# A change to a kernel

A Trainium2 kernel in raw Bass. Each change is traced through the code before it is run; then its result is given, and at the end why.

## The inputs

From the reference program:

~~~python
D_MODEL = 1024
BATCH = 1
SEQ = 256
DEPTH = 1
DEC_BATCH = 8
DEC_SEQ = 4
PAST_LEN = 256
PAGE_SIZE = 128
HEAD_DIM = 64
H_A = 8
HKV_A = 1
G_A = H_A // HKV_A
H_IDX = 8
D_IDX = 64
TOPK_A_MAX = 256
H_B = 8
HKV_B = 2
G_B = H_B // HKV_B
MOBA_BLOCK = 256
TOPK_B = 3
D_FF = 2752
ROPE_THETA = 10000.0
EPS = 1e-6
Q_BLOCK = 128
W_QA = H_A * HEAD_DIM
W_KA = HKV_A * HEAD_DIM
W_VA = HKV_A * HEAD_DIM
W_QI = H_IDX * D_IDX
W_KI = D_IDX
W_WI = H_IDX
W_QB = H_B * HEAD_DIM
W_KB = HKV_B * HEAD_DIM
W_VB = HKV_B * HEAD_DIM
N_IN = W_QA + W_KA + W_VA + W_QI + W_KI + W_WI + W_QB + W_KB + W_VB + 2 * D_MODEL
kernel_name = "hybrid_dsa_moba_macaron_step"
_drawn_inputs = setup_inputs
def setup_inputs(seed: int = 0) -> dict:
    key = jax.random.key(seed)
    ks = jax.random.split(key, 32)
    n_pages = PAST_LEN // PAGE_SIZE
    n_used = DEC_BATCH * n_pages
    n_pool = n_used + n_used // 4
    def nrm(k, shape, scale=1.0):
        return jax.random.normal(k, shape, jnp.float32) * scale
    def gain(k, shape):
        return 1.0 + 0.01 * jax.random.normal(k, shape, jnp.float32)
    page_table = jax.random.permutation(ks[7], n_pool)[:n_used].reshape(DEC_BATCH, n_pages).astype(jnp.int32)
    return {
        "x_prompt": nrm(ks[0], (BATCH, SEQ, D_MODEL)),
        "x_sample": nrm(ks[1], (DEC_BATCH, DEC_SEQ, D_MODEL)),
        "cache_k_a": nrm(ks[2], (DEPTH, n_pool, PAGE_SIZE, HKV_A, HEAD_DIM)),
        "cache_v_a": nrm(ks[3], (DEPTH, n_pool, PAGE_SIZE, HKV_A, HEAD_DIM)),
        "cache_kidx_a": nrm(ks[4], (DEPTH, n_pool, PAGE_SIZE, D_IDX)),
        "cache_k_b": nrm(ks[5], (DEPTH, n_pool, PAGE_SIZE, HKV_B, HEAD_DIM)),
        "cache_v_b": nrm(ks[6], (DEPTH, n_pool, PAGE_SIZE, HKV_B, HEAD_DIM)),
        "page_table": page_table,
        "ffn1_norm": gain(ks[8], (DEPTH, D_MODEL)),
        "ffn1_w_in": nrm(ks[9], (DEPTH, D_MODEL, 2 * D_FF), D_MODEL ** -0.5),
        "ffn1_w_out": nrm(ks[10], (DEPTH, D_FF, D_MODEL), D_FF ** -0.5),
        "mix_norm": gain(ks[11], (DEPTH, D_MODEL)),
        "w_in": nrm(ks[12], (DEPTH, D_MODEL, N_IN), D_MODEL ** -0.5),
        "q_norm_a": gain(ks[13], (DEPTH, HEAD_DIM)),
        "k_norm_a": gain(ks[14], (DEPTH, HEAD_DIM)),
        "q_norm_b": gain(ks[15], (DEPTH, HEAD_DIM)),
        "k_norm_b": gain(ks[16], (DEPTH, HEAD_DIM)),
        "gate_bias": nrm(ks[17], (DEPTH, 2 * D_MODEL), 0.01),
        "w_up_a": nrm(ks[18], (DEPTH, H_A * HEAD_DIM, D_MODEL), (H_A * HEAD_DIM) ** -0.5),
        "w_up_b": nrm(ks[19], (DEPTH, H_B * HEAD_DIM, D_MODEL), (H_B * HEAD_DIM) ** -0.5),
        "w_out": nrm(ks[20], (DEPTH, D_MODEL, D_MODEL), D_MODEL ** -0.5),
        "ffn2_norm": gain(ks[21], (DEPTH, D_MODEL)),
        "ffn2_w_in": nrm(ks[22], (DEPTH, D_MODEL, 2 * D_FF), D_MODEL ** -0.5),
        "ffn2_w_out": nrm(ks[23], (DEPTH, D_FF, D_MODEL), D_FF ** -0.5),
    }
def setup_inputs(seed=0):
    import zlib
    import numpy as np
    out = dict(_drawn_inputs(seed))
    spreads = {}
    factors = {'ffn1_norm': 7.722,
     'mix_norm': 4.898,
     'q_norm_a': 52.953,
     'k_norm_a': 32.371,
     'q_norm_b': 56.998,
     'k_norm_b': 22.032,
     'gate_bias': 64.0,
     'ffn2_norm': 42.088}
    for name, (base, spread) in spreads.items():
        noise = np.random.default_rng([zlib.crc32(name.encode()), seed]).standard_normal(out[name].shape)
        drawn = base * np.exp(spread * noise) if base else spread * noise
        out[name] = __import__('jax').numpy.asarray(drawn.astype(out[name].dtype))
    for name, factor in factors.items():
        out[name] = (out[name] * factor).astype(out[name].dtype)
    return out
~~~

## The kernel

This version passes the check below. Parts that the changes do not touch are left out, as marked.

~~~python
from contextlib import ExitStack
import numpy as np
import concourse.bass as bass
from concourse import mybir
F32 = mybir.dt.float32
F32R = mybir.dt.float32r
BF16 = mybir.dt.bfloat16
I32 = mybir.dt.int32
ALU = mybir.AluOpType
ACT = mybir.ActivationFunctionType
AX = mybir.AxisListType.X
P = 128
EPS = 1e-6
ROPE_THETA = 10000.0
NEG = -float(2.0 ** 100)
TAKEN = -3.0e38
TAKEN_LIMIT = -2.0e38
NP_TOK, N_SEQ, N_NEW = 256, 8, 4
NS_TOK = N_SEQ * N_NEW
N = NP_TOK + NS_TOK
PAST = 256
PAGE = 128
NPG = PAST // PAGE
HD = 64
HEADS = 8
TOPK_PROMPT = NP_TOK // 4
TOPK_SAMPLE = (PAST + N_NEW) // 4
NK_S = PAST + NS_TOK
D = 1024
KB = D // P
DFF = 2752
FB = -(-DFF // P)
FTAIL = DFF - (FB - 1) * P
TC = 256
NR, NU = 3, 4
AHEAD = NU
C_ID, C_SWAP, C_BLK, C_ONE = 0, P, 2 * P, 3 * P
C_COS, C_SIN = 4 * P, 4 * P + N
C_CAUSAL = C_SIN + N
C_MASKS = C_CAUSAL + 2 * P
C_EXP = C_MASKS + NK_S
C_EXPT = C_EXP + 2 * P
C_HSEL = C_EXPT + 2 * NS_TOK
C_ALL = C_HSEL + HEADS
def shape_constants():
# ... lines 46 to 48 left out
    pos = np.concatenate([np.arange(NP_TOK), np.tile(PAST + np.arange(N_NEW), N_SEQ)]).astype(np.float32)
    ang = (pos[None, :] * inv[:, None]).astype(np.float32)
    c[:, C_COS:C_COS + N] = np.tile(np.cos(ang), (4, 1))
    c[:, C_SIN:C_SIN + N] = np.tile(np.concatenate([-np.sin(ang), np.sin(ang)]), (2, 1))
# ... lines 53 to 93 left out
    def one(*cols):
        tiles.append([(0, P, 0, KB, a, w, "w_in", 0, s) for a, w, s in cols])
    ffn(1)
    first["P"] = len(tiles), len(units)
# ... lines 98 to 136 left out
U_QI, U_KA, U_KI, U_KB, U_VB, U_VW, U_QB, U_QA, U_GATE, U_END = 0, 4, 5, 6, 7, 8, 9, 13, 17, 33
NORMED = [U_KA, U_KB] + list(range(U_QB, U_QA + 4))
LAST_QUERY = {U_KB: 0, U_QB + 3: 1, U_QA + 3: 2}
ROTATED = [u for u in range(U_GATE) if u not in (U_VB, U_VW)]
GAIN_OF = {U_KA: 41, U_KB: 43} | {u: 42 for u in range(U_QB, U_QB + 4)} | {u: 40 for u in range(U_QA, U_QA + 4)}
GAIN_ROWS = 44
IDX, MOBA, DSA = 0, 1, 2
N_STEPS = 24
STEPS_OF_SLOT = {12 + i: [2 * i, 2 * i + 1] for i in range(4)} | {u: [u - 9] for u in range(17, U_END)}
KEY_SLOTS = {u: (2 * u - 2, 2 * u - 1) for u in range(1, 7)}
TOK_SLOT = 11
ROT_DELAY = 3
CHORE_SLOT, CHORES_PER_SLOT = 18, 3
def step_kind(m):
    kind, a = divmod(m, 8)
    return (kind, 1, a) if a < 4 else (kind, 0, a - 4) if a < 6 else (kind, 2, a - 6)
def step_heads(form, i):
    return (i // 2, [2 * (i % 2), 2 * (i % 2) + 1], 2 * P) if form == 1 else (i, [0, 1, 2, 3], P)
def out_group(m):
    kind, form, i = step_kind(m)
    g = (kind - 1) * 3 + {1: 0, 0: 1, 2: 2}[form]
    return g, i == {1: 3, 0: 1, 2: 1}[form]
def build(nc, a, o):
# ... lines 160 to 168 left out
    with ctx:
        sems = {}
        def sem(name):
            sems[name] = ctx.enter_context(nc.semaphore(name))
            return sems[name]
        here = [-(-nc.sbuf_base // 128) * 128]
        def sb(name, shape, dt=F32, at=None):
            size = int(np.prod(shape[1:])) * (2 if dt == BF16 else 4)
            where = here[0] if at is None else at
            t = nc.alloc_sbuf_tensor_at(name, shape, dt, offset=where)
            if at is None:
                here[0] += -(-size // 32) * 32
            return t, where
        def new(name, shape, dt=F32):
            return sb(name, shape, dt)[0]
# ... lines 184 to 198 left out
        ahi, _ = sb("ahi", [P, 4, N], F32R, at=blk(4))
        alo, _ = sb("alo", [P, 4, N], F32R, at=blk(16))
        gates, _ = sb("gates", [P, 16, N], at=blk(20))
# ... lines 202 to 206 left out
        ytok, _ = sb("ytok", [P, 3, D], at=at_kt)
        mhi, _ = sb("mhi", [P, KB, N], F32R, at=blk(36))
        mlo, _ = sb("mlo", [P, KB, N], F32R, at=at_kt)
        va_pg = new("va_pg", [P, N_SEQ * NPG, HD])
        vb_pg = new("vb_pg", [P, N_SEQ * NPG, P])
# ... lines 212 to 238 left out
        sel_s = new("sel_s", [NS_TOK, NK_S], BF16)
        nmax = new("nmax", [P, 4 * N_STEPS])
        rsum = new("rsum", [P, 4 * N_STEPS])
        rinv = new("rinv", [P, 4 * N_STEPS])
        wi_p = new("wi_p", [P, 2, HEADS])
        wsel = new("wsel", [P, 2, HEADS])
        wcol = new("wcol", [P, 2])
        wexp = new("wexp", [P, 2, NS_TOK])
        assert here[0] <= nc.sbuf_usable_end and end_kraw <= nc.sbuf_usable_end, (here, end_kraw, nc.sbuf_usable_end)
        ps = [ctx.enter_context(nc.psum_tensor(f"ps{i}", [P, 512], F32)) for i in range(8)]
        zloc = ([qi[:, i, :] for i in range(4)] + [kv[:, i, :] for i in range(5)]
                + [qb[:, i, :] for i in range(4)] + [qa[:, i, :] for i in range(4)])
        KT_OF = {IDX: 0, MOBA: 1, DSA: 2}
        Q_OF = {IDX: qi, MOBA: qb, DSA: qa}
        K_OF = {IDX: kv[:, 1, :], MOBA: kv[:, 2, :], DSA: kv[:, 0, :]}
        c_ = lambda at, n, rows_=P: cst[0:rows_, at:at + n]
        raw_in = [sem(f"raw_in{i}") for i in range(NR)]
        up_b_done, gated, x_rest_in = sem("up_b_done"), sem("gated"), sem("x_rest_in")
        (const_in, consts_in, x_in, rows_in, ptab_in, pages_in, out_done, gains_T, gains_ready, scaled_gains, masks_ready,
         xT_done, x_ready, squares_ready, ms_done, root_ready, rstd_ready, scaled, n_hi, n_lo,
         w_hi, w_lo, unit_done, gate_scaled, up_scaled, silu_done, pair_free, prod_ready, h_hi, h_lo, down_evac, keysT_done, keysT_act, keysT_dve,
         z_ready, zsq_ready, zg_ready, zms_done, zroot_ready, zrstd_ready, zn_ready, swapped, rot_ready, rot_cos, z_final, tok_T, tok_ready, wexp_ps, wexp_ready,
         qz_ready, qz_zero, logits_done, max_done, soft_done, idx_acc, score_ps, score_ready, sel_ready, rinv_ready,
         probs_ready, probsT_done, probsT_ready, pv_done, out_hi, out_lo, va2_ready, sig_ready, m_scaled, m_hi, m_lo,
         o_evac, yT_done, y_ready, dve_chain, act_chain, pool_chain, wi_ready) = [sem(s) for s in (
             "const_in consts_in x_in rows_in ptab_in pages_in out_done gains_T gains_ready scaled_gains masks_ready "
             "xT_done x_ready squares_ready ms_done root_ready rstd_ready scaled n_hi n_lo "
             "w_hi w_lo unit_done gate_scaled up_scaled silu_done pair_free prod_ready h_hi h_lo down_evac keysT_done keysT_act keysT_dve "
             "z_ready zsq_ready zg_ready zms_done zroot_ready zrstd_ready zn_ready swapped rot_ready rot_cos z_final tok_T tok_ready wexp_ps wexp_ready "
             "qz_ready qz_zero logits_done max_done soft_done idx_acc score_ps score_ready sel_ready rinv_ready "
             "probs_ready probsT_done probsT_ready pv_done out_hi out_lo va2_ready sig_ready m_scaled m_hi m_lo "
             "o_evac yT_done y_ready dve_chain act_chain pool_chain wi_ready").split()]
        LOOP_TILES, LOOP_UNITS, LOOP_PAIRS = 6, 12, 6
        G_LOOPS = FB // 2 // 3
        G_HEAD = 2
        D_LOOPS = D // TC // 2
        FIRST_SPLITS = {1: (0,), 5: (1,), 8: (2, 3)}
        MS_AFTER = (2, 1)
        MS_BANK = (7, 0, 7)
        BANKS_FREE = 3
        DOWN_FREE = 3
        UP_B_BANK = (7, 6, 2, 3)
        KEYS_BANK = (3, 0)
        def landed_per_turn(n):
            return landed[n + LOOP_TILES] - landed[n]
        def keys_of(g):
            return kt[:, g // 4, :, :].rearrange("p b k -> p (b k)")[:, (g % 4) * 512:(g % 4 + 1) * 512]
        def index_among(u, those):
            return those.index(u)
        def sample_columns(ap, kind, s):
            order = "p (b s m t) -> p s m b t" if kind == MOBA else "p (b m s t) -> p s m b t"
            return ap.rearrange(order, b=N_SEQ, m=4, s=2, t=N_NEW)[:, s]
        def z_bank(u):
            return (6, 7, 1, 2)[u] if u < 4 else 6 + u % 2
        def last_of_bank(u):
            return u - 2 if u >= 6 else u - 4
        def out_views(t, bank, kind, form):
            if form < 2:
                return [(t[:, :, form * P:(form + 1) * P], bank[:, :].rearrange("p (m q) -> p m q", m=4))]
            halves = [slice(s * HD, (s + 1) * HD) for s in range(2)]
            return [(t[h, :, NP_TOK:N].rearrange("p m (b t) -> p m b t", t=N_NEW),
                     sample_columns(bank[h, 0:2 * P], kind, s)) for s, h in enumerate(halves)]
        block = ctx.enter_context(nc.Block())
        @block.sync
        def _(sp):
# ... lines 304 to 318 left out
            sp.dma_start(xtok[0:NS_TOK, 2, :], a["x_sample"].rearrange("b t d -> (b t) d")).then_inc(x_in, 16)
            for cols, x_part_in in ((slice(0, D // 2), x_in), (slice(D // 2, D), x_rest_in)):
                sp.dma_start(xtok[:, 0:2, cols], a["x_prompt"].rearrange("b (t p) d -> p (b t) d", p=P)[:, :, cols])\
                    .then_inc(x_part_in, 16)
# ... lines 323 to 345 left out
        def _(pool):
            pool_ops = [0]
            def squares(r, ready, base):
                n = pool_ops[0]
                for k in range(KB + 1):
                    if k < KB:
# ... lines 352 to 354 left out
                        dst = sq_block[k % 2] if k else ssq
                        nc.gpsimd.tensor_tensor(dst, x[:, k, :], x[:, k, :], ALU.mult).then_inc(pool_chain, 1)
                    if k >= 2:
                        pool.wait_ge(pool_chain, n + 2 * k - 2)
# ... lines 359 to 380 left out
            def sample_queries(kind):
                if kind == IDX:
                    pool.wait_ge(keysT_done, 12)
                    nc.gpsimd.memset(qz[:], 0.0).then_inc(qz_zero, 1)
                    pool.wait_ge(qz_zero, 1)
                for s in range(2):
                    half = slice(s * HD, (s + 1) * HD)
                    dst = sample_columns(qz[half, kind, :], kind, s)
                    src = Q_OF[kind][half, :, NP_TOK:N].rearrange("p m (b t) -> p m b t", t=N_NEW)
                    nc.gpsimd.tensor_copy(dst, src).then_inc(qz_ready, 1)
                    pool.wait_ge(qz_ready, 2 * kind + s + 1)
            def weigh(m):
                kind, form, i = step_kind(m)
                nh, w = {1: (2, 2 * P), 0: (4, P), 2: (1, NK_S)}[form]
                pool.wait_ge(rinv_ready, m - 7)
                pool.wait_ge(soft_done, m + 1)
                pv = probs[:, m % 2, 0:nh * w].rearrange("p (h k) -> p h k", h=nh)
                r = rinv[:, 4 * m:4 * m + nh].unsqueeze(2).to_broadcast([P, nh, w])
                nc.gpsimd.tensor_tensor(pv, pv, r, ALU.mult).then_inc(probs_ready, 1)
            for u in range(U_END):
                if u - 1 != NORMED[-1]:
# ... lines 402 to 404 left out
                if u - ROT_DELAY in ROTATED:
                    i = index_among(u - ROT_DELAY, ROTATED)
                    z = zloc[u - ROT_DELAY]
                    pool.wait_ge(swapped, i + 1)
                    nc.gpsimd.tensor_tensor(z, z, c_(C_COS, N), ALU.mult).then_inc(rot_cos, 1)
                    pool.wait_ge(rot_cos, i + 1)
                    pool.wait_ge(rot_ready, i + 1)
                    nc.gpsimd.tensor_tensor(z, z, rot_tmp[:, i % 2, :], ALU.add).then_inc(z_final, 1)
                    if u - ROT_DELAY in LAST_QUERY:
                        pool.wait_ge(z_final, i + 1)
# ... lines 415 to 418 left out
                if u - 1 in NORMED:
                    i = index_among(u - 1, NORMED)
                    pool.wait_ge(zg_ready, i + 1)
                    pool.wait_ge(zrstd_ready, i + 1)
                    nc.gpsimd.tensor_tensor(zloc[u - 1], zloc[u - 1], roots[:, i % 2, :], ALU.mult).then_inc(zn_ready, 1)
                if u == TOK_SLOT:
                    pool.wait_ge(tok_ready, 3)
# ... lines 426 to 430 left out
        def _(act):
            act.dma_start(cst[:, 0:P], a["constants"][:, 0:P]).then_inc(const_in, 16)
            act.dma_start(rows[:], a["gain_rows"]).then_inc(rows_in, 16)
            def split_hi(v, it=0):
                n, c0, w, nk = units[v]
                step = 0 if isinstance(it, int) else landed_per_turn(n)
                act.wait_ge(raw_in[n % NR], landed[n] + step * it)
                if v >= NU:
                    act.wait_ge(unit_done, v - NU + 1 + LOOP_UNITS * it)
                nc.scalar.activation(whi[:, v % NU, 0:nk, 0:w], raw[:, n % NR, 0:nk, c0:c0 + w], ACT.Copy)\
                    .then_inc(w_hi, 1)
            preloads = [0]
            def preload(function):
                c = 5 + preloads[0]
                preloads[0] += 1
                nc.scalar.activation(eps_col[:, c:c + 1], eps_col[:, 0:1], function)
            def root(r):
                act.wait_ge(ms_done, r + 1)
                nc.scalar.activation(rms, ps[MS_BANK[r]][:, 0:N], ACT.Sqrt, bias=eps_col[:, 0:1]).then_inc(root_ready, 1)
            def norm_hi(r, k, it=0):
                act.wait_ge(scaled, KB * r + k + 1 + 4 * it)
                at = slice(k, k + 1) if isinstance(it, int) else bass.ds(4 * it + k, 1)
                nc.scalar.activation(nhi[:, at, :], tmp[:, k % 2, :, :], ACT.Copy).then_inc(n_hi, 1)
# ... lines 454 to 482 left out
            def gate_up(f):
                for p in range(G_HEAD):
                    pair(f, p)
                with act.Fori(0, G_LOOPS) as it:
                    for p in range(G_HEAD, G_HEAD + LOOP_PAIRS):
                        pair(f, p, it)
                for p in range(G_HEAD + G_LOOPS * LOOP_PAIRS, FB):
                    pair(f, p)
            def down_turn(it):
                v0 = first["D1"][1]
                for j in range(LOOP_UNITS):
                    if j % 6 >= 4:
                        norm_hi(1, 2 * (j // 6) + j % 6 - 4, it)
                    split_hi(v0 + j + AHEAD, it)
# ... lines 497 to 499 left out
            vp = first["P"][1]
            def attend(m):
                if 8 <= m - 2 < N_STEPS:
                    n = m - 2 - 8
                    act.wait_ge(probsT_done, n + 1)
                    if n >= 2:
                        act.wait_ge(pv_done, n - 1)
                    if step_kind(m - 2)[1] == 2:
                        nc.scalar.activation(probsT[:, n % 2, 0:256], ps[2 + n % 2][:, 0:256], ACT.Copy)
                        nc.scalar.activation(probsT[0:NS_TOK, n % 2, 256:384], ps[2 + n % 2][0:NS_TOK, 256:384],
                                             ACT.Copy).then_inc(probsT_ready, 1)
                    else:
                        nc.scalar.activation(probsT[:, n % 2, :], ps[2 + n % 2][:, :], ACT.Copy).then_inc(probsT_ready, 1)
                if m < N_STEPS:
                    kind, form, i = step_kind(m)
                    nh, w = {1: (2, 2 * P), 0: (4, P), 2: (1, NK_S)}[form]
                    if m >= 2:
                        k2, f2, i2 = step_kind(m - 2)
                        if k2 != IDX:
                            act.wait_ge(probsT_done, m - 2 - 8 + 1)
                        elif f2 != 2:
                            act.wait_ge(idx_acc, m - 2 + 1)
                        else:
                            act.wait_ge(score_ps, i2 + 1)
                    act.wait_ge(logits_done, m + 1)
                    if kind == IDX:
                        nc.scalar.activation(probs[:, m % 2, 0:nh * w], ps[m % 2][:, 0:nh * w], ACT.Relu).then_inc(soft_done, 1)
                    else:
                        act.wait_ge(max_done, m - 7)
                        for h in range(nh):
                            ins = nc.scalar.activation(probs[:, m % 2, h * w:(h + 1) * w], ps[m % 2][:, h * w:(h + 1) * w],
                                                       ACT.Exp, bias=nmax[:, 4 * m + h:4 * m + h + 1],
                                                       accum_out=rsum[:, 4 * m + h:4 * m + h + 1])
                        ins.then_inc(soft_done, 1)
            def outputs_hi(m):
                if 8 <= m - 2 < N_STEPS and out_group(m - 2)[1]:
                    g = out_group(m - 2)[0]
                    kind, form, _ = step_kind(m - 2)
                    act.wait_ge(pv_done, m - 2 - 8 + 1)
                    dst_t = bhi if kind == MOBA else ahi
                    for dst, src in out_views(dst_t, ps[5 - g % 2], kind, form):
                        ins = nc.scalar.activation(dst, src, ACT.Copy)
                    ins.then_inc(out_hi, 1)
            for u in range(U_END):
                last_root = u - 1 == NORMED[-1]
                for m in STEPS_OF_SLOT.get(u, []):
                    if not last_root:
                        attend(m)
                if u == TOK_SLOT:
                    for t in range(3):
# ... lines 550 to 557 left out
                for m in STEPS_OF_SLOT.get(u, []):
                    outputs_hi(m)
                if u == 0:
                    preload(ACT.Sqrt)
# ... lines 562 to 570 left out
                if u in NORMED:
                    i = index_among(u, NORMED)
                    z = zloc[u]
                    act.wait_ge(z_ready, u + 1)
                    if i >= 2:
                        act.wait_ge(zms_done, i - 1)
                    nc.scalar.activation(act_tmp[:, i % 2, 0, :], z, ACT.Square).then_inc(zsq_ready, 1)
                    act.wait_ge(zsq_ready, i + 1)
                    nc.scalar.activation(z, z, ACT.Copy, scale=gains[:, GAIN_OF[u]:GAIN_OF[u] + 1]).then_inc(zg_ready, 1)
                for g in KEY_SLOTS.get(u, ())[0:1]:
                    act.wait_ge(keysT_done, g + 1)
                    nc.scalar.activation(keys_of(g), ps[KEYS_BANK[0]][:, :], ACT.Copy).then_inc(keysT_act, 1)
                if last_root:
                    for m in STEPS_OF_SLOT.get(u, []):
                        attend(m)
            for m in (N_STEPS, N_STEPS + 1):
                attend(m)
                outputs_hi(m)
            preload(ACT.Sigmoid)
            vu = first["U"][1]
            act.wait_ge(z_ready, U_END)
            def gate(j):
                for b in (j, 8 + j):
                    nc.scalar.activation(gates[:, b, :], gates[:, b, :], ACT.Sigmoid,
                                         bias=gains[:, 24 + b:25 + b]).then_inc(sig_ready, 1)
            gate(0)
            for j in range(8):
                if j < 7:
                    gate(j + 1)
                split_hi(vu + j + AHEAD)
                act.wait_ge(m_scaled, j + 1)
                nc.scalar.activation(mhi[:, j, :], tmp[:, j % 2, 0, :], ACT.Copy).then_inc(m_hi, 1)
            vo = first["O"][1]
            for j in range(8):
                split_hi(vo + j + AHEAD)
                norm_hi(2, j)
            gate_up(2)
            vd = first["D2"][1]
            for j in range(2 * LOOP_UNITS):
                if vd + j + AHEAD < len(units):
                    split_hi(vd + j + AHEAD)
        @block.vector
        def _(dve):
            chained = [0]
            def link(ins):
                chained[0] += 1
                ins.then_inc(dve_chain, 1)
                dve.wait_ge(dve_chain, chained[0])
            def split_lo(v, it=0):
                n, c0, w, nk = units[v]
                dve.wait_ge(w_hi, v + 1 + LOOP_UNITS * it)
                nc.vector.tensor_tensor(wlo[:, v % NU, 0:nk, 0:w], raw[:, n % NR, 0:nk, c0:c0 + w],
                                        whi[:, v % NU, 0:nk, 0:w].bitcast(F32), ALU.subtract).then_inc(w_lo, 1)
# ... lines 624 to 629 left out
            for c in (40, 42):
                nc.vector.tensor_scalar(gains[:, c:c + 1], gains[:, c:c + 1], HD ** -0.5, None, ALU.mult).then_inc(scaled_gains, 1)
            def scale(r, k, ready, base, it=0):
                dve.wait_ge(ready, base + k + 1 + 4 * it)
                if isinstance(it, int):
                    at, g = slice(k, k + 1), slice(8 * r + k, 8 * r + k + 1)
                    if k >= 2:
                        dve.wait_ge(n_lo, KB * r + k - 1)
                else:
                    at, g = bass.ds(4 * it + k, 1), bass.ds(4 * it + 8 * r + k, 1)
                    dve.wait_ge(n_lo, KB * r + k - 1 + 4 * it)
                nc.vector.tensor_scalar(tmp[:, k % 2, :, :], x[:, at, :], gains[:, g], None, ALU.mult).then_inc(scaled, 1)
            def norm_lo(r, k, it=0):
                dve.wait_ge(n_hi, KB * r + k + 1 + 4 * it)
                at = slice(k, k + 1) if isinstance(it, int) else bass.ds(4 * it + k, 1)
                nc.vector.tensor_tensor(nlo[:, at, :], tmp[:, k % 2, :, :], nhi[:, at, :].bitcast(F32),
                                        ALU.subtract).then_inc(n_lo, 1)
            def inverse_rms(r):
                dve.wait_ge(root_ready, r + 1)
                link(nc.vector.reciprocal(rstd[:], rms))
            for k in range(KB + 1):
                if k < KB:
                    scale(0, k, x_ready, 0)
                if k:
                    norm_lo(0, k - 1)
                for v in FIRST_SPLITS.get(k, ()):
                    split_lo(v)
            dve.wait_ge(consts_in, 16)
            nc.vector.tensor_copy(idb[:], c_(C_ID, P)).then_inc(masks_ready, 1)
            nc.vector.tensor_copy(causalb[:], c_(C_CAUSAL, 2 * P)).then_inc(masks_ready, 1)
            def pair(f, p, it=0):
# ... lines 661 to 668 left out
                nc.vector.tensor_tensor(act_tmp[0:w, p % 2, 0, :], ps[2 * (p % 3)][0:w, 0:N], rstd[0:w, :],
                                        ALU.mult).then_inc(gate_scaled, 1)
                if gp >= 2:
                    dve.wait_ge(h_lo, gp - 1 + LOOP_PAIRS * it)
                nc.vector.tensor_tensor(tmp[0:w, p % 2, 0, :], ps[2 * (p % 3) + 1][0:w, 0:N], rstd[0:w, :],
                                        ALU.mult).then_inc(pair_free, 1)
                if p:
                    split_lo(v - 1 + AHEAD, it)
                dve.wait_ge(silu_done, gp + 1 + LOOP_PAIRS * it)
                dve.wait_ge(pair_free, gp + 1 + BANKS_FREE + LOOP_PAIRS * it)
                nc.vector.tensor_tensor(tmp[0:w, p % 2, 0, :], act_tmp[0:w, p % 2, 0, :], tmp[0:w, p % 2, 0, :],
                                        ALU.mult).then_inc(prod_ready, 1)
                if p:
                    split_lo(v + AHEAD, it)
# ... lines 683 to 686 left out
            def gate_up(f):
                for p in range(G_HEAD):
                    pair(f, p)
                with dve.Fori(0, G_LOOPS) as it:
                    for p in range(G_HEAD, G_HEAD + LOOP_PAIRS):
                        pair(f, p, it)
                for p in range(G_HEAD + G_LOOPS * LOOP_PAIRS, FB):
                    pair(f, p)
# ... lines 695 to 724 left out
            def top_k(work, rounds, final, mask, kind_final):
                r = work.shape[0]
                def one_round(n):
                    link(nc.vector.max(best[0:r, :], work[:]))
                    if n == rounds - 1 and kind_final:
                        link(nc.vector.memset(best[0:r, kind_final:8], TAKEN))
                    link(nc.vector.match_replace(work[:], best[0:r, :], work[:], TAKEN))
                def finish():
                    link(nc.vector.tensor_scalar(work[:], work[:], TAKEN_LIMIT, NEG, ALU.is_gt, ALU.mult))
                    nc.vector.tensor_tensor(final[:], work[:], mask, ALU.add).then_inc(sel_ready, 1)
                return [lambda n=n: one_round(n) for n in range(rounds)] + [finish]
            chores = (top_k(acc1, TOPK_PROMPT // 8, sel1, c_(C_CAUSAL, 2 * P), 0)
                      + top_k(acc0, TOPK_PROMPT // 8, sel0, c_(C_CAUSAL + P, P), 0)
                      + top_k(acc_s, -(-TOPK_SAMPLE // 8), sel_s, c_(C_MASKS, NK_S, NS_TOK), TOPK_SAMPLE % 8))
            def attend(m):
                if 8 <= m < N_STEPS:
                    kind, form, i = step_kind(m)
                    nh, w = {1: (2, 2 * P), 0: (4, P), 2: (1, NK_S)}[form]
                    dve.wait_ge(logits_done, m + 1)
                    nc.vector.tensor_reduce(nmax[:, 4 * m:4 * m + nh], ps[m % 2][:, 0:nh * w].rearrange("p (h k) -> p h k", h=nh),
                                            AX, ALU.max, negate=True).then_inc(max_done, 1)
                if m == 8:
                    dve.wait_ge(score_ps, 2)
                    nc.vector.tensor_tensor(acc_s[:], ps[3][0:NS_TOK, 0:NK_S], c_(C_MASKS, NK_S, NS_TOK), ALU.add)\
                        .then_inc(score_ready, 1)
                    dve.wait_ge(score_ready, 1)
            def attend_late(m):
# ... lines 752 to 767 left out
                if 8 <= m < N_STEPS:
                    nh = {1: 2, 0: 4, 2: 1}[step_kind(m)[1]]
                    dve.wait_ge(soft_done, m + 1)
                    nc.vector.reciprocal(rinv[:, 4 * m:4 * m + nh], rsum[:, 4 * m:4 * m + nh]).then_inc(rinv_ready, 1)
            def outputs_lo(m):
                if 8 <= m - 2 < N_STEPS and out_group(m - 2)[1]:
                    g = out_group(m - 2)[0]
                    kind, form, _ = step_kind(m - 2)
                    dve.wait_ge(out_hi, g + 1)
                    lo_t, hi_t = (blo, bhi) if kind == MOBA else (alo, ahi)
                    for (dst, src), (hi, _) in zip(out_views(lo_t, ps[5 - g % 2], kind, form),
                                                   out_views(hi_t, ps[5 - g % 2], kind, form)):
                        ins = nc.vector.tensor_tensor(dst, src, hi.bitcast(F32), ALU.subtract)
                    ins.then_inc(out_lo, 1)
            for u in range(U_END):
                for m in STEPS_OF_SLOT.get(u, []):
                    attend(m)
                if u >= CHORE_SLOT:
                    for _ in range(CHORES_PER_SLOT):
# ... lines 787 to 796 left out
                bank = ps[z_bank(u)]
                if u < U_GATE:
                    w = units[vp + u][2]
                    nc.vector.tensor_tensor(zloc[u][0:w], bank[0:w, 0:N], rstd[0:w, :], ALU.mult).then_inc(z_ready, 1)
                else:
                    nc.vector.tensor_tensor(gates[:, u - U_GATE, :], bank[:, 0:N], rstd[:], ALU.mult).then_inc(z_ready, 1)
                if u:
                    split_lo(vp + u + AHEAD)
                for m in STEPS_OF_SLOT.get(u, []):
                    outputs_lo(m)
                if u - ROT_DELAY in ROTATED:
                    i = index_among(u - ROT_DELAY, ROTATED)
                    dve.wait_ge(swapped, i + 1)
                    if i >= 2:
                        dve.wait_ge(z_final, i - 1)
                    nc.vector.tensor_tensor(rot_tmp[:, i % 2, :], ps[4][:, 0:N], c_(C_SIN, N), ALU.mult).then_inc(rot_ready, 1)
                if last_root:
                    for m in STEPS_OF_SLOT.get(u, []):
# ... lines 815 to 822 left out
                if u == TOK_SLOT:
                    dve.wait_ge(tok_ready, 3)
                    nc.vector.tensor_scalar(wi_p[:], tok[:, 0:2, 448:456], HEADS ** -0.5, HD ** -0.5,
                                            ALU.mult, ALU.mult).then_inc(wi_ready, 1)
                    dve.wait_ge(wi_ready, 1)
                    dve.wait_ge(wexp_ps, 1)
                    hs = c_(C_HSEL, HEADS).unsqueeze(1).to_broadcast([P, 2, HEADS])
                    link(nc.vector.tensor_tensor(wsel[:], ps[3][:, 0:2 * HEADS].rearrange("p (g h) -> p g h", g=2), hs, ALU.mult))
                    link(nc.vector.tensor_reduce(wcol[:], wsel[:], AX, ALU.add))
                    link(nc.vector.tensor_scalar(wcol[:], wcol[:], HEADS ** -0.5, HD ** -0.5, ALU.mult, ALU.mult))
                    for g in range(2):
                        nc.vector.tensor_scalar(wexp[:, g, :], c_(C_EXPT + g * NS_TOK, NS_TOK), wcol[:, g:g + 1], None,
                                                ALU.mult).then_inc(wexp_ready, 1)
            for m in (N_STEPS, N_STEPS + 1):
                outputs_lo(m)
            assert not chores
            vu = first["U"][1]
            def merged_lo(j):
                dve.wait_ge(m_hi, j + 1)
                nc.vector.tensor_tensor(mlo[:, j, :], tmp[:, j % 2, 0, :], mhi[:, j, :].bitcast(F32), ALU.subtract).then_inc(m_lo, 1)
            def gate_b(j):
                dve.wait_ge(sig_ready, 2 * j + 2)
                dve.wait_ge(up_b_done, j + 1)
                nc.vector.tensor_tensor(gates[:, 8 + j, :], gates[:, 8 + j, :], ps[UP_B_BANK[j % 4]][:, 0:N],
                                        ALU.mult).then_inc(gated, 1)
            gate_b(0)
            for j in range(8):
                dve.wait_ge(unit_done, vu + j + 1)
                nc.vector.tensor_tensor(gates[:, j, :], gates[:, j, :], ps[j % 2][:, 0:N], ALU.mult).then_inc(gated, 1)
                dve.wait_ge(gated, 2 * j + 2)
                nc.vector.tensor_tensor(tmp[:, j % 2, 0, :], gates[:, j, :], gates[:, 8 + j, :], ALU.add).then_inc(m_scaled, 1)
                if j < 7:
                    gate_b(j + 1)
                if j < 6:
                    split_lo(vu + j + AHEAD)
                merged_lo(j)
            for j in (6, 7):
                split_lo(vu + j + AHEAD)
            vo = first["O"][1]
            for j in range(8):
                dve.wait_ge(unit_done, vo + j + 1)
                nc.vector.tensor_tensor(x[:, j, :], ps[4 + j % 2][:, 0:N], x[:, j, :], ALU.add).then_inc(o_evac, 1)
                scale(2, j, o_evac, 0)
                if j < 6:
                    split_lo(vo + j + AHEAD)
                norm_lo(2, j)
            for j in (6, 7):
                split_lo(vo + j + AHEAD)
            gate_up(2)
            def y_out(k):
                dve.wait_ge(yT_done, k + 1)
                bank = ps[k % 2]
                nc.vector.tensor_copy(ytok[:, 0:2, k * P:(k + 1) * P], bank[:, 0:2 * P].rearrange("p (t c) -> p t c", t=2))
                nc.vector.tensor_copy(ytok[0:NS_TOK, 2, k * P:(k + 1) * P], bank[0:NS_TOK, 2 * P:3 * P]).then_inc(y_ready, 1)
# ... lines 877 to 881 left out
        def _(pe):
            def unit(v, out, xs, it=0, kl=None, start=True, stop=True, wait_x=None, done=None):
                n, c0, w, nk = units[v]
                pe.wait_ge(w_lo, v + 1 + LOOP_UNITS * it)
                ks = range(nk) if kl is None else kl
                for i, k in enumerate(ks):
                    if wait_x:
                        wait_x(k)
                    hi, lo, r = xs(k)
                    h, l = whi[0:r, v % NU, k, 0:w], wlo[0:r, v % NU, k, 0:w]
                    nc.tensor.matmul(out[0:w, 0:N], h, hi, start=start and i == 0, stop=False)
                    nc.tensor.matmul(out[0:w, 0:N], h, lo, start=False, stop=False)
                    ins = nc.tensor.matmul(out[0:w, 0:N], l, hi, start=False, stop=stop and i == len(ks) - 1)
                ins.then_inc(unit_done if done is None else done, 1)
# ... lines 896 to 899 left out
            for k in range(KB):
                if k == 0:
                    pe.wait_ge(x_in, 32)
                if k == KB // 2:
                    pe.wait_ge(x_rest_in, 16)
                if k >= 4:
                    pe.wait_ge(x_ready, k - 3)
# ... lines 907 to 911 left out
            def mean_square(r):
                if r == 0:
                    pe.wait_ge(consts_in, 16)
                pe.wait_ge(squares_ready, r + 1)
                nc.tensor.matmul(ps[MS_BANK[r]][:, 0:N], c_(C_ONE, P), ssq, start=True, stop=True).then_inc(ms_done, 1)
            normed = lambda k: (nhi[:, k, :], nlo[:, k, :], P)
            def pair(f, p, it=0, r=None):
                v = first[f"G{f}"][1] + 2 * p
                pe.wait_ge(pair_free, (f - 1) * FB + p + 1 + LOOP_PAIRS * it)
                for g in range(2):
                    wait_x = (lambda k: pe.wait_ge(n_lo, KB * r + k + 1)) if r is not None and g == 0 else None
                    unit(v + g, ps[2 * (p % 3) + g], normed, it, wait_x=wait_x)
                    if p < G_HEAD and 2 * p + g == MS_AFTER[f - 1]:
                        mean_square((0, 2)[f - 1])
            def gate_up(f, r):
                for p in range(G_HEAD):
                    pair(f, p, r=r if p == 0 else None)
                with pe.Fori(0, G_LOOPS) as it:
                    for p in range(G_HEAD, G_HEAD + LOOP_PAIRS):
                        pair(f, p, it)
                for p in range(G_HEAD + G_LOOPS * LOOP_PAIRS, FB):
                    pair(f, p)
# ... lines 934 to 946 left out
            def keys_T(g):
                if g == 0:
                    pe.wait_ge(pages_in, 16 * 7 * N_SEQ * NPG)
                if g == 1:
                    pe.wait_ge(root_ready, 2)
                if g >= 2:
                    pe.wait_ge((keysT_act, keysT_dve)[g % 2], g // 2)
                for j in range(4):
                    ins = nc.tensor.transpose(ps[KEYS_BANK[g % 2]][:, j * P:(j + 1) * P], kraw[:, g // 4, (g % 4) * 4 + j, :], ident)
                ins.then_inc(keysT_done, 1)
# ... lines 957 to 1002 left out
            def sample_scores():
                pe.wait_ge(wexp_ready, 2)
                for g in range(2):
                    pe.wait_ge(soft_done, 6 + g + 1)
                    nc.tensor.matmul(ps[3][0:NS_TOK, 0:NK_S], wexp[:, g, :], probs[:, g, 0:NK_S],
                                     start=g == 0, stop=g == 1).then_inc(score_ps, 1)
            def probs_T(m):
                if 8 <= m < N_STEPS:
                    n = m - 8
                    form = step_kind(m)[1]
                    pr = probs[:, m % 2, :]
                    pe.wait_ge(probs_ready, n + 1)
                    if n >= 2:
                        pe.wait_ge(probsT_ready, n - 1)
                    if n == 1:
                        pe.wait_ge(score_ready, 1)
                    bank = ps[2 + n % 2]
                    if form == 2:
                        for j in range(2):
                            nc.tensor.transpose(bank[:, j * P:(j + 1) * P], pr[:, j * P:(j + 1) * P], ident)
                        ins = nc.tensor.transpose(bank[0:NS_TOK, 2 * P:3 * P], pr[:, PAST:NK_S], ident)
                    else:
                        for j in range(4):
                            ins = nc.tensor.transpose(bank[:, j * P:(j + 1) * P], pr[:, j * P:(j + 1) * P], ident)
                    ins.then_inc(probsT_done, 1)
            def outputs(m):
                if 8 <= m < N_STEPS:
                    n = m - 8
                    kind, form, i = step_kind(m)
                    g, _ = out_group(m)
                    bank = ps[5 - g % 2]
                    pe.wait_ge(probsT_ready, n + 1)
                    if i == 0 and g >= 2:
                        pe.wait_ge(out_lo, g - 1)
                    if n == 0:
                        pe.wait_ge(zroot_ready, len(NORMED))
                    if g == 1 and i == 0:
                        pe.wait_ge(rot_ready, len(ROTATED))
                    pT = probsT[:, n % 2, :]
                    if form == 2:
                        if kind == DSA and i == 0:
                            pe.wait_ge(va2_ready, 2)
                        v_new = va2[:, :] if kind == DSA else tok[0:NS_TOK, 2, 256:384]
                        cols = slice(i * P, (i + 1) * P)
                        nc.tensor.matmul(bank[:, cols], v_new, pT[0:NS_TOK, 2 * P:3 * P], start=True, stop=False)
                        for b in range(4):
                            for j in range(NPG):
                                pg = (4 * i + b) * NPG + j
                                last = b == 3 and j == NPG - 1
                                rhs = pT[:, j * P + 32 * b:j * P + 32 * b + 32]
                                dst = slice(i * P + 32 * b, i * P + 32 * b + 32)
                                if kind == MOBA:
                                    ins = nc.tensor.matmul(bank[:, dst], vb_pg[:, pg, :], rhs, start=False, stop=last)
                                else:
                                    for s in range(2):
                                        ins = nc.tensor.matmul(bank[s * HD:(s + 1) * HD, dst], va_pg[:, pg, :], rhs,
                                                               start=False, stop=last)
                    else:
                        half, blocks, w = step_heads(form, i)
                        vc = 384 if kind == DSA else 256 + half * HD
                        for j, b in enumerate(blocks):
                            for t in range(w // P):
                                ins = nc.tensor.matmul(bank[half * HD:(half + 1) * HD, b * P:(b + 1) * P],
                                                       tok[:, t, vc:vc + HD], pT[:, (j * (w // P) + t) * P:(j * (w // P) + t + 1) * P],
                                                       start=t == 0, stop=t == w // P - 1)
                    ins.then_inc(pv_done, 1)
            vp = first["P"][1]
            for u in range(U_END):
                for m in STEPS_OF_SLOT.get(u, []):
                    logits(m)
                if u == TOK_SLOT:
                    pe.wait_ge(z_final, index_among(U_KB, ROTATED) + 1)
                    pe.wait_ge(z_ready, U_VW + 1)
                    for t in range(3):
                        r = P if t < 2 else NS_TOK
# ... lines 1078 to 1081 left out
                if u >= 4:
                    pe.wait_ge(z_ready, last_of_bank(u) + 1)
                wait_x = (lambda k: pe.wait_ge(n_lo, KB + k + 1)) if u == 0 else None
                unit(vp + u, ps[z_bank(u)], normed, wait_x=wait_x)
                if u == 0:
                    mean_square(1)
# ... lines 1088 to 1102 left out
                    for g in range(2):
                        ins = nc.tensor.matmul(ps[3][:, g * HEADS:(g + 1) * HEADS], c_(C_EXP + g * P, P, NS_TOK),
                                               tok[0:NS_TOK, 2, 448:456], start=True, stop=True)
                    ins.then_inc(wexp_ps, 1)
                for g in KEY_SLOTS.get(u, ()):
                    keys_T(g)
                for m in STEPS_OF_SLOT.get(u, []):
                    if m == 7:
                        sample_scores()
                    outputs(m - 2)
                    probs_T(m - 1)
            vu = first["U"][1]
            up_a = lambda j: unit(vu + j, ps[j % 2], lambda k: (ahi[:, k, :], alo[:, k, :], P), kl=range(4))
            up_b = lambda j: unit(vu + j, ps[UP_B_BANK[j % 4]], lambda k: (bhi[:, k - 4, :], blo[:, k - 4, :], P),
                                  kl=range(4, 8), done=up_b_done)
            pe.wait_ge(out_lo, 3)
            pe.wait_ge(z_ready, U_END - 1)
            up_b(0)
            outputs(N_STEPS - 2)
            probs_T(N_STEPS - 1)
            pe.wait_ge(z_ready, U_END)
            up_b(1)
            outputs(N_STEPS - 1)
            up_b(2)
            up_b(3)
            pe.wait_ge(out_lo, 6)
            for j in range(8):
                if j >= 4:
                    pe.wait_ge(gated, 2 * j - 6)
                    up_b(j)
                if j >= 2:
                    pe.wait_ge(m_scaled, j - 1)
                up_a(j)
            vo = first["O"][1]
            for j in range(8):
                if j >= 2:
                    pe.wait_ge(o_evac, j - 1)
                wait_x = (lambda k: pe.wait_ge(m_lo, k + 1)) if j == 0 else None
                unit(vo + j, ps[4 + j % 2], lambda k: (mhi[:, k, :], mlo[:, k, :], P), wait_x=wait_x)
            gate_up(2, 2)
            def y_T(k):
                pe.wait_ge(down_evac, DOWN_FREE + KB + k + 1)
                if k >= 2:
                    pe.wait_ge(y_ready, k - 1)
                for t in range(3):
                    r = P if t < 2 else NS_TOK
                    ins = nc.tensor.transpose(ps[k % 2][0:r, t * P:(t + 1) * P], x[:, k, t * P:t * P + r], ident)
                ins.then_inc(yT_done, 1)
            def y_T_before(q):
                for k in (2 * q - 2, 2 * q - 1):
                    y_T(k)
            down_turn(2, 0, 0, between=lambda e, it: y_T_before(1) if e == 3 else None)
            down_turn(2, 0, 2, between=lambda e, it: y_T_before(2 + e // 3) if e % 3 == 0 else None)
            for k in range(KB - 2, KB):
                y_T(k)
INPUTS = ("x_prompt x_sample cache_k_a cache_v_a cache_kidx_a cache_k_b cache_v_b page_table ffn1_w_in "
          "ffn1_w_out w_in w_up_a w_up_b w_out ffn2_w_in ffn2_w_out").split()
WIDE_GAINS = "ffn1_norm mix_norm ffn2_norm gate_bias".split()
HEAD_GAINS = "q_norm_a k_norm_a q_norm_b k_norm_b".split()
LAYER_WEIGHTS = "ffn1_w_in ffn1_w_out w_in w_up_a w_up_b w_out ffn2_w_in ffn2_w_out".split()
def kernel(**inputs):
# ... lines 1164 to 1167 left out
    for name in INPUTS:
        v = np.ascontiguousarray(inputs[name])
        arrays[f"in_{name}"] = v
        a[name] = nc.dram_tensor(f"in_{name}", v.shape, mybir.dt.from_np(v.dtype), kind="ExternalInput").ap()
# ... lines 1172 to 1174 left out
    rows += [np.tile(np.asarray(inputs[n]).reshape(1, HD), (1, 2)) for n in HEAD_GAINS]
    arrays["in_gain_rows"] = np.ascontiguousarray(np.concatenate(rows))
    a["gain_rows"] = nc.dram_tensor("in_gain_rows", (GAIN_ROWS, P), F32, kind="ExternalInput").ap()
    arrays["in_constants"] = shape_constants()
    a["constants"] = nc.dram_tensor("in_constants", (P, C_ALL), F32, kind="ExternalInput").ap()
# ... lines 1180 to 1184 left out
    for name, shape in returned:
        t = nc.dram_tensor(f"out_{name}", shape, F32, kind="ExternalOutput").ap()
# ... lines 1187 to 1195 left out
~~~

## The check

Each version is built for the chip and then run in the instruction-level simulator with its race detector on. The run must end, and the outputs must be finite and agree with the reference within bounds. A version can fail by a data race, a semaphore race, a deadlock, NaN or inf, wrong values, a read of memory that it has not written, or a refusal by the build. The simulator fills memory that was never written with NaN and refuses most reads of bytes that still belong to an earlier tile.

## Change 1, to the kernel above

~~~diff
--- before.py
+++ after.py
@@ -253,7 +253,7 @@
         K_OF = {IDX: kv[:, 1, :], MOBA: kv[:, 2, :], DSA: kv[:, 0, :]}
         c_ = lambda at, n, rows_=P: cst[0:rows_, at:at + n]
         raw_in = [sem(f"raw_in{i}") for i in range(NR)]
-        up_b_done, gated, x_rest_in = sem("up_b_done"), sem("gated"), sem("x_rest_in")
+        up_b_done, a_gated, b_gated, x_rest_in = [sem(s) for s in "up_b_done a_gated b_gated x_rest_in".split()]
         (const_in, consts_in, x_in, rows_in, ptab_in, pages_in, out_done, gains_T, gains_ready, scaled_gains, masks_ready,
          xT_done, x_ready, squares_ready, ms_done, root_ready, rstd_ready, scaled, n_hi, n_lo,
          w_hi, w_lo, unit_done, gate_scaled, up_scaled, silu_done, pair_free, prod_ready, h_hi, h_lo, down_evac, keysT_done, keysT_act, keysT_dve,
@@ -272,11 +272,12 @@
         G_LOOPS = FB // 2 // 3
         G_HEAD = 2
         D_LOOPS = D // TC // 2
-        FIRST_SPLITS = {1: (0,), 5: (1,), 8: (2, 3)}
+        FIRST_SPLITS = {4: (0,), 7: (1,), 8: (2, 3)}
         MS_AFTER = (2, 1)
         MS_BANK = (7, 0, 7)
         BANKS_FREE = 3
         DOWN_FREE = 3
+        UP_A_BANK = (0, 1, 4, 5)
         UP_B_BANK = (7, 6, 2, 3)
         KEYS_BANK = (3, 0)
         def landed_per_turn(n):
@@ -583,23 +584,26 @@
                 if last_root:
                     for m in STEPS_OF_SLOT.get(u, []):
                         attend(m)
-            for m in (N_STEPS, N_STEPS + 1):
-                attend(m)
-                outputs_hi(m)
             preload(ACT.Sigmoid)
+            attend(N_STEPS)
             vu = first["U"][1]
-            act.wait_ge(z_ready, U_END)
             def gate(j):
                 for b in (j, 8 + j):
+                    act.wait_ge(z_ready, U_GATE + b + 1)
                     nc.scalar.activation(gates[:, b, :], gates[:, b, :], ACT.Sigmoid,
                                          bias=gains[:, 24 + b:25 + b]).then_inc(sig_ready, 1)
             gate(0)
+            attend(N_STEPS + 1)
+            gate(1)
+            gate(2)
+            outputs_hi(N_STEPS + 1)
+            gate(3)
             for j in range(8):
-                if j < 7:
-                    gate(j + 1)
                 split_hi(vu + j + AHEAD)
                 act.wait_ge(m_scaled, j + 1)
                 nc.scalar.activation(mhi[:, j, :], tmp[:, j % 2, 0, :], ACT.Copy).then_inc(m_hi, 1)
+                if j < 4:
+                    gate(j + 4)
             vo = first["O"][1]
             for j in range(8):
                 split_hi(vo + j + AHEAD)
@@ -833,8 +837,6 @@
                     for g in range(2):
                         nc.vector.tensor_scalar(wexp[:, g, :], c_(C_EXPT + g * NS_TOK, NS_TOK), wcol[:, g:g + 1], None,
                                                 ALU.mult).then_inc(wexp_ready, 1)
-            for m in (N_STEPS, N_STEPS + 1):
-                outputs_lo(m)
             assert not chores
             vu = first["U"][1]
             def merged_lo(j):
@@ -844,18 +846,24 @@
                 dve.wait_ge(sig_ready, 2 * j + 2)
                 dve.wait_ge(up_b_done, j + 1)
                 nc.vector.tensor_tensor(gates[:, 8 + j, :], gates[:, 8 + j, :], ps[UP_B_BANK[j % 4]][:, 0:N],
-                                        ALU.mult).then_inc(gated, 1)
+                                        ALU.mult).then_inc(b_gated, 1)
             gate_b(0)
+            gate_b(1)
+            outputs_lo(N_STEPS + 1)
+            gate_b(2)
+            gate_b(3)
             for j in range(8):
                 dve.wait_ge(unit_done, vu + j + 1)
-                nc.vector.tensor_tensor(gates[:, j, :], gates[:, j, :], ps[j % 2][:, 0:N], ALU.mult).then_inc(gated, 1)
-                dve.wait_ge(gated, 2 * j + 2)
+                nc.vector.tensor_tensor(gates[:, j, :], gates[:, j, :], ps[UP_A_BANK[j % 4]][:, 0:N],
+                                        ALU.mult).then_inc(a_gated, 1)
+                dve.wait_ge(a_gated, j + 1)
+                dve.wait_ge(b_gated, j + 1)
                 nc.vector.tensor_tensor(tmp[:, j % 2, 0, :], gates[:, j, :], gates[:, 8 + j, :], ALU.add).then_inc(m_scaled, 1)
-                if j < 7:
-                    gate_b(j + 1)
                 if j < 6:
                     split_lo(vu + j + AHEAD)
                 merged_lo(j)
+                if j < 4:
+                    gate_b(j + 4)
             for j in (6, 7):
                 split_lo(vu + j + AHEAD)
             vo = first["O"][1]
@@ -1112,7 +1120,7 @@
                     outputs(m - 2)
                     probs_T(m - 1)
             vu = first["U"][1]
-            up_a = lambda j: unit(vu + j, ps[j % 2], lambda k: (ahi[:, k, :], alo[:, k, :], P), kl=range(4))
+            up_a = lambda j: unit(vu + j, ps[UP_A_BANK[j % 4]], lambda k: (ahi[:, k, :], alo[:, k, :], P), kl=range(4))
             up_b = lambda j: unit(vu + j, ps[UP_B_BANK[j % 4]], lambda k: (bhi[:, k - 4, :], blo[:, k - 4, :], P),
                                   kl=range(4, 8), done=up_b_done)
             pe.wait_ge(out_lo, 3)
@@ -1128,10 +1136,9 @@
             pe.wait_ge(out_lo, 6)
             for j in range(8):
                 if j >= 4:
-                    pe.wait_ge(gated, 2 * j - 6)
+                    pe.wait_ge(b_gated, j - 3)
                     up_b(j)
-                if j >= 2:
-                    pe.wait_ge(m_scaled, j - 1)
+                    pe.wait_ge(a_gated, j - 3)
                 up_a(j)
             vo = first["O"][1]
             for j in range(8):
~~~

### Trace

1. The hunks in order.
 - Semaphores: `gated` becomes `a_gated` and `b_gated`, one more semaphore in all.
 - `FIRST_SPLITS` becomes `{4: (0,), 7: (1,), 8: (2, 3)}`, and `UP_A_BANK = (0, 1, 4, 5)` is new.
 - ACT tail: `attend(24)`, `attend(25)`, `outputs_hi` and `gate` are interleaved. `outputs_hi(24)` goes, and the single `z_ready` wait becomes one wait per gate block. Later gates run four ahead.
 - DVE: the pair `outputs_lo(24)`, `outputs_lo(25)` goes. `gate_b(0..3)` come first with `outputs_lo(25)` among them, and later `gate_b` run four ahead.
 - DVE reads up-A results from `ps[UP_A_BANK[j % 4]]`.
 - PE: `up_a` writes `ps[UP_A_BANK[j % 4]]`. The waits are `b_gated >= j-3` and `a_gated >= j-3` from j=4, and the `m_scaled` wait from j=2 goes.

2. Are the dropped calls at m=24 needed? They act on step 22. `step_kind(22)` has kind 2, a=6, so it returns (2, 2, 0). `out_group` compares i=0 with 1 and gives False, so both calls were empty. For m=25, step 23 gives i=1, g=5, bank `ps[4]`. Both `outputs_hi(25)` and `outputs_lo(25)` remain.

3. Can the ACT order stall? `attend(24)` waits `probsT_done >= 15` and `pv_done >= 13`. `gate(0)` waits `z_ready >= 18`, then 26. `attend(25)` waits `probsT_done >= 16`, and PE issues `probs_T(23)` right after `outputs(22)`, which needs only `probsT_ready` 15 from `attend(24)`. `outputs_hi(25)` waits `pv_done >= 16`, from `outputs(23)`, which needs `probsT_ready` 16 from `attend(25)`. In the printed lines nothing there waits for a DVE step beyond `z_ready` 33 and `w_lo`. The weights for vu..vu+3 are split by `split_lo(vp + u + AHEAD)` up to u=32. The chain ends.

4. Can DVE stall? `gate_b(0)` needs `sig_ready` 2 and `up_b_done` 1; `gate_b(1)` needs 4 and 2. `outputs_lo(25)` needs `out_hi` 6, issued after gates 1 and 2. `gate_b(2)`, `gate_b(3)` need `sig_ready` 6, 8 and `up_b_done` 3, 4. PE issues `up_b(2)`, `up_b(3)` before `pe.wait_ge(out_lo, 6)`. Every producer precedes its need.

5. Loop at j=0: DVE waits `unit_done` vu+1, raises `a_gated` to 1, forms the sum, then runs `split_lo(vu+4)`. ACT `split_hi(vu+4)` needs `unit_done` vu+1, met by `up_a(0)`. `merged_lo(0)` needs `m_hi` 1. `gate_b(4)` needs `sig_ready` 10, from `gate(4)` after that copy, and `up_b_done` 5. PE `up_b(4)` needs `b_gated` 1 and `w_lo` vu+5, both already given. Trips 1 to 3 follow the same pattern, and j=4 to 7 have no `gate_b`. No cycle.

6. Are the new semaphores counted soundly? Only DVE raises each, in program order. `a_gated >= j+1` and `b_gated >= j+1` cover both gate operands. For j=7, `b_gated` is 8 after `gate_b(7)` in trip 3. The sum's operands are therefore complete.

7. Up-B banks 7, 6, 2, 3: `up_b(4)` reuses bank 7 after `b_gated` 1, and `up_b(7)` reuses bank 3 after `b_gated` 4. Banks 2 and 3 first hold transposed probabilities; `outputs(23)` waits `probsT_ready` 16, which follows ACT's reads of both, before `up_b(2)`. These are ordered.

8. Up-A banks within the loop: `up_a(0..3)` use 0, 1, 4, 5. Banks 4 and 5 held output groups 5 and 4. `pe.wait_ge(out_lo, 6)` follows DVE's read, which itself followed `out_hi` 6, so both readers are done. `up_a(4)` in bank 0 waits `a_gated` 1, `up_a(6)` in bank 4 waits `a_gated` 3, `up_a(7)` in bank 5 waits `a_gated` 4. Reuse inside the loop is ordered.

9. Who uses banks 4 and 5 next? The output projection does: `unit(vo + j, ps[4 + j % 2], ...)`. Before the change up-A used only banks 0 and 1. Now `up_a(6)` leaves its result in bank 4, read by DVE at trip 6 through `ps[UP_A_BANK[6 % 4]]`. Does anything order that read before the projection's j=0 matmul, which has `start=True`?

10. PE after `up_a(7)`: at j=0 there is no `o_evac` wait, since it starts at `if j >= 2`. `unit` waits `w_lo >= vo + 1`. ACT's `split_hi(vu + j + AHEAD)` ends at vu+11 and the next loop begins at vo+4, so vo = vu+8. `split_lo(vu+8)` is DVE's trip 4, before trip 6. The remaining wait at k=0 is `m_lo >= 1`, from `merged_lo(0)` in trip 0. Then PE writes `ps[4][0:128, 0:288]`.

11. Could an earlier PE wait cover trip 6? The last ones are `b_gated >= 4` and `a_gated >= 4` before up-B/up-A 7. DVE trip 6 raises `a_gated` to 7, and no PE wait asks for that. At k=1 to 5 the waits are `m_lo` 2 to 6. Only k=6 with `m_lo >= 7` comes after trip 6's read. So the matmuls for k=0 to 5 are unordered with DVE's read of bank 4. That is the same bank and the same partitions on two engines; the Trainium skill's PSUM page says the hardware does not arbitrate such an access but raises a collision error. If PE is early, the read would also take projection sums.

12. Bank 5 for comparison: `up_a(7)` is read in trip 7. The projection's j=1 comes after j=0's k=7 wait for `m_lo >= 8`, which follows that read. It is ordered, so only bank 4 is open.

13. `FIRST_SPLITS` delays units 0 and 1 on DVE to k=4 and k=7. PE's first unit waits `w_lo >= 1`. Units 0 to 3 take separate slots `v % NU`, and all four are split by k=8. The loads' release waits are left out; no printed line depends on the earlier position.

14. Early sigmoids: each gate block waits `z_ready` for its own index, U_GATE+b+1, so ACT reads each after DVE wrote it. The later `gate_b` waits `sig_ready` 2j+2, and up-A's gating follows `b_gated` j+1 of an earlier trip or call, hence also that sigmoid. These are ordered.

15. Forecast: no deadlock or uninitialised read precedes the projection. The fault is the missing order between DVE's trip-6 read of `ps[4]` and the first projection matmul into `ps[4]`. The absence of an ordering wait holds on every schedule, so a race detector should report it; wrong values are possible only by timing and rank behind it.

Verdict before the run: it fails with a data race (chance of passing: 4 in 100).

### Result

The version failed with a data race.

~~~text
PsumBankConflict: PSUM bank conflict (core 0): DVE READ(ps4) and the earlier PE WRITE(ps4) both use PSUM bank 4, partitions 0-31, and nothing orders them: the earlier instruction is PE instruction #2956 and engine DVE is only synchronized with PE instructions through #2929.
Prior Instruction I-5989 :  PE Matmult out=[dt.float32@ps4_set:[[512, 128], [1, 288]]] in=[dt.float32r@mhi_72_set+1152:[[2304, 128], [1, 288]], dt.float32r@wlo_51_set+1536:[[4096, 128], [1, 128]]] start_tensor_calc=False stop_tensor_calc=False tile_size=(128, 128) tile_position=(0, 0) 
Current Instruction I-3038 : DVE TensorTensor wait:S[unit_done]>=108 out=[dt.float32@gates_65_set+1728:[[4608, 128], [1, 288]]] in=[dt.float32@gates_65_set+1728:[[4608, 128], [1, 288]], dt.float32@ps4_set:[[512, 128], [1, 288]]] op=AluOpType.mult  update:S[a_gated]++1
~~~

## Trying a fix

Steps 9 to 11 found it. The DVE instruction waits `unit_done` 108 (vu = 101) and uses `gates` offset 1728 = 6 × 288: trip 6. PE's `mhi` offset 1152 = 4 × 288 is k=4 of projection unit 109. PE needs `a_gated` 7 before that unit.

~~~diff
--- before.py
+++ after.py
@@ -1145,4 +1145,6 @@
                 if j >= 2:
                     pe.wait_ge(o_evac, j - 1)
+                if j == 0:
+                    pe.wait_ge(a_gated, 7)
                 wait_x = (lambda k: pe.wait_ge(m_lo, k + 1)) if j == 0 else None
                 unit(vo + j, ps[4 + j % 2], lambda k: (mhi[:, k, :], mlo[:, k, :], P), wait_x=wait_x)
~~~

DVE alone raises `a_gated`, and its seventh increment completes the read of `ps[4]`, so the projection's first write follows it. Trip 6 needs only `up_a(6)`, earlier gates and splits, all issued before this wait, so no cycle arises. Bank 5 is ordered by `m_lo` 8, and banks 0 to 3 by the same wait. A fault further on that the race hid remains the main risk, and looks small. Chance of passing: 93 in 100.

The patched version passed the check.

The pass confirms the cause and cures the fault: `a_gated` 7 orders exactly the missing read; the patched version was not run on a chip. "Trip 6 needs only `up_a(6)`, earlier gates and splits" is false: `merged_lo(5)` before it also waits `m_hi` 6 from ACT, which is harmless, since ACT reaches that copy without anything that PE issues after the new wait. Given up is that projection k=0 to 5 may start before that read is done. Untried: `UP_A_BANK = (4, 5, 0, 1)` would let `a_gated` 5 suffice.

## Why change 1 failed

The Trainium skill's page "PSUM — Partial Sum Buffer" gives the rule: two engines must not use one bank and quadrant at once. In the original kernel, up-A used only `ps[j % 2]`, which kept it off bank 4. A chip would be harmed too if the accesses meet, with a collision error and wrong data. A projection write landing before the read would also replace up-A sums (not run).

The trace in hindsight. The forecast of the trace was right. Steps 9 to 11 decide it and hold.

Step 3 is false twice, harmlessly. It says `outputs(22)` "needs only `probsT_ready` 15"; with i=0 and g=5 it also waits `out_lo` 4 and `va2_ready` 2. It says "nothing there waits for a DVE step beyond `z_ready` 33 and `w_lo`"; `weigh(23)` also waits `rinv_ready` 16, raised by DVE in the partly left-out `attend_late`.

Step 13 rests partly on left-out load lines. The patched version keeps the new `FIRST_SPLITS` and gate order, which settles those doubts for the simulator only.

To carry over. When a phase is given more PSUM banks, check the last tile left in each new bank against the next phase's first write there, counting which wait on the writer actually covers the reader.
